# A change to a kernel

A Trainium2 kernel in raw Bass. Each change is traced through the code before it is run; then its result is given, and at the end why.

## The inputs

From the reference program:

~~~python
D_MODEL = 1024
BATCH = 1
SEQ = 2048
DEPTH = 1
CHUNK = 64
HEAD_DIM = 64
SWA_HEADS = 8
SWA_KV_HEADS = 2
SWA_WINDOW = 128
SWA_CHUNKS = SWA_WINDOW // CHUNK
FOX_HEADS = 8
FOX_BLOCK = 128
N_BUCKETS = 32
MAX_DISTANCE = 128
D_FF = 2816
CONV_WIDTH = 3
EPS = 1e-6
SWA_Q = SWA_HEADS * HEAD_DIM
SWA_KV = SWA_KV_HEADS * HEAD_DIM
FOX_W = FOX_HEADS * HEAD_DIM
MIX_WIDTH = SWA_Q + FOX_W
D_IN = SWA_Q + 2 * SWA_KV + 3 * FOX_W + FOX_HEADS
SPLITS = [SWA_Q, SWA_Q + SWA_KV, SWA_Q + 2 * SWA_KV,
          SWA_Q + 2 * SWA_KV + FOX_W, SWA_Q + 2 * SWA_KV + 2 * FOX_W,
          SWA_Q + 2 * SWA_KV + 3 * FOX_W]
kernel_name = "hymba_swa_sink_fox_convffn_sandwich"
_drawn_inputs = setup_inputs
def setup_inputs(seed: int = 0) -> dict:
    key = jax.random.key(seed)
    ks = jax.random.split(key, 16)
    nrm = jax.random.normal
    f32 = jnp.float32
    x = nrm(ks[0], (BATCH, SEQ, D_MODEL), f32)
    w_in = nrm(ks[1], (DEPTH, D_MODEL, D_IN), f32) * D_MODEL ** -0.5
    w_out = nrm(ks[2], (DEPTH, MIX_WIDTH, D_MODEL), f32) * MIX_WIDTH ** -0.5
    swa_sinks = nrm(ks[3], (DEPTH, SWA_HEADS), f32)
    fox_forget_b = (jnp.linspace(1.0, 6.0, FOX_HEADS, dtype=f32)[None, :]
                    + 0.1 * nrm(ks[4], (DEPTH, FOX_HEADS), f32))
    rel_bias_table = 0.5 * nrm(ks[5], (N_BUCKETS, SWA_HEADS), f32)
    pre_attn_g = 1.0 + 0.05 * nrm(ks[6], (DEPTH, D_MODEL), f32)
    post_attn_g = 1.0 + 0.05 * nrm(ks[7], (DEPTH, D_MODEL), f32)
    pre_ffn_g = 1.0 + 0.05 * nrm(ks[8], (DEPTH, D_MODEL), f32)
    post_ffn_g = 1.0 + 0.05 * nrm(ks[9], (DEPTH, D_MODEL), f32)
    w_up = nrm(ks[10], (DEPTH, D_MODEL, 2 * D_FF), f32) * D_MODEL ** -0.5
    conv_w = nrm(ks[11], (DEPTH, CONV_WIDTH, 2 * D_FF), f32) * CONV_WIDTH ** -0.5
    conv_b = 0.01 * nrm(ks[12], (DEPTH, 2 * D_FF), f32)
    w_down = nrm(ks[13], (DEPTH, D_FF, D_MODEL), f32) * D_FF ** -0.5
    return {"x": x, "w_in": w_in, "w_out": w_out, "swa_sinks": swa_sinks,
            "fox_forget_b": fox_forget_b, "rel_bias_table": rel_bias_table,
            "pre_attn_g": pre_attn_g, "post_attn_g": post_attn_g,
            "pre_ffn_g": pre_ffn_g, "post_ffn_g": post_ffn_g,
            "w_up": w_up, "conv_w": conv_w, "conv_b": conv_b, "w_down": w_down}
def setup_inputs(seed=0):
    import zlib
    import numpy as np
    out = dict(_drawn_inputs(seed))
    spreads = {}
    factors = {'swa_sinks': 8.0, 'conv_b': 7.02}
    for name, (base, spread) in spreads.items():
        noise = np.random.default_rng([zlib.crc32(name.encode()), seed]).standard_normal(out[name].shape)
        drawn = base * np.exp(spread * noise) if base else spread * noise
        out[name] = __import__('jax').numpy.asarray(drawn.astype(out[name].dtype))
    for name, factor in factors.items():
        out[name] = (out[name] * factor).astype(out[name].dtype)
    return out
~~~

## The kernel

This version passes the check below. Parts that the changes do not touch are left out, as marked.

~~~python
from contextlib import ExitStack
import numpy as np
import concourse.bass as bass
from concourse import mybir
F32 = mybir.dt.float32
F32R = mybir.dt.float32r
ALU = mybir.AluOpType
ACT = mybir.ActivationFunctionType
AX_X = mybir.AxisListType.X
ds = bass.ds
P = 128
D = 1024
S = 2048
KD = D // P
BLK = 512
NB = S // BLK
ST = BLK // P
HD = 64
H = 8
KVH = 2
CHUNK = 64
NCH = S // CHUNK
NPROJ = (H + 2 * KVH + 3 * H) * HD
NPAN = NPROJ // P
QA, KA, VA = 0, H * HD, (H + KVH) * HD
QB = (H + 2 * KVH) * HD
KB, VB = QB + H * HD, QB + 2 * H * HD
# ... lines 28 to 34 left out
def bucket_table():
    rel = np.arange(-(2 * CHUNK - 1), CHUNK)
# ... lines 37 to 48 left out
    def sb(self, name, shape, dt=F32):
        return self.ctx.enter_context(self.nc.sbuf_tensor(f"{self.name}_{name}", shape, dt))
# ... lines 51 to 59 left out
def three_passes(nc, out, w_hi, w_lo, x_hi, x_lo, start, stop):
    nc.tensor.matmul(out, w_hi, x_hi, start=start, stop=False)
    nc.tensor.matmul(out, w_hi, x_lo, start=False, stop=False)
    return nc.tensor.matmul(out, w_lo, x_hi, start=False, stop=stop)
# ... lines 64 to 73 left out
def project(nc, turns, x, w_in, pre_g, forget_b, onehot, rel_table, ident, projT, F_parts, negF, bias_copies, window_bias):
    PAIR = 2 * CHUNK
    DIST = PAIR + CHUNK - 1
    with ExitStack() as ctx:
# ... lines 78 to 102 left out
        F_scaled_sb = m.sb("F_scaled_sb", [H, S])
        F_split = m.sb("F_split", [H, 2, S], F32R)
# ... lines 105 to 147 left out
        def h_at(tile, n, k):
            return tile[:, (n % 2) * KD + k] if isinstance(n, int) else tile[:, ds((n % 2) * KD + k, 1)].rearrange("p o s -> p (o s)")
        with nc.Block() as block:
            @block.sync
            def _(sp):
# ... lines 153 to 159 left out
                sp.dma_start(bias_copies.rearrange("(h q i) -> h q i", h=H, q=CHUNK),
                             by_distance[:].rearrange("h (o i) -> h o i", o=1).to_broadcast([H, CHUNK, DIST])).then_inc(copies_out, 16)
                sp.wait_ge(copies_out, 16)
                for h in range(H):
                    first = h * CHUNK * DIST + CHUNK - 1
                    rows = bias_copies[first:first + CHUNK * (DIST - 1)].rearrange("(q i) -> q i", q=CHUNK)
                    sp.dma_start(window_bias[h % 2 * CHUNK:(h % 2 + 1) * CHUNK, h // 2], rows[:, 0:PAIR]).then_inc(bias_in, 16)
                with sp.Fori(0, NB) as b:
                    with sp.Fori(0, PAIRS) as j:
                        for p in range(2):
                            sp.wait_ge(w_split, b * NPAN + j * 2 + (p + 1))
                            sp.dma_start(w_raw[:, p], w_view[:, :, ds((j * 2 + p) * P, P)]).then_inc(w_landed[p], 16)
                    for e in range(2):
                        sp.wait_ge(F_scaled, b * 3 + (e + 2))
                        sp.dma_start(F_parts[e][:, ds(b * BLK, BLK)], F_split[:, e, ds(b * BLK, BLK)].bitcast(F32)).then_inc(F_stored, 16)
# ... lines 175 to 177 left out
            def _(pool):
# ... lines 179 to 182 left out
                def rows(b, n):
                    pool.wait_ge(rows_ready, n + 1)
                    pool.dma_start(xr[:], x_blocks[b] if isinstance(b, int) else x_blocks[ds(b, 1)].rearrange("o p t d -> p (o t) d")).then_inc(x_in, 16)
# ... lines 186 to 192 left out
            def _(act):
# ... lines 194 to 203 left out
                def panel(b, j, p):
# ... lines 205 to 207 left out
                    nc.scalar.activation(out_sb[:, p], pp[:, p], ACT.Copy).then_inc(evacuated, 1)
                    act.wait_ge(evacuated, n + 3)
                    act.dma_start(projT[ds((j * 2 + p) * P, P), ds(b * BLK, BLK)], out_sb[:, p]).then_inc(stored[p], 16)
                def high(n, k):
                    act.wait_ge(transposed, n * KD + (k + 1))
                    nc.scalar.activation(h_at(h_hi, n, k), tp[:, k % 2], ACT.Copy, scale=gain[:, k:k + 1]).then_inc(hi_done, 1)
# ... lines 214 to 242 left out
            def _(dve):
# ... lines 244 to 276 left out
                def block_of(b, more):
# ... lines 278 to 289 left out
                    F_cols = ds(b * BLK, BLK)
# ... lines 291 to 297 left out
                    pairs(b, 3, MOVE)
                    dve.wait_ge(F_scaled, b * 3 + 2)
                    nc.vector.tensor_tensor(F_split[:, 1, F_cols], F_scaled_sb[:, F_cols], F_split[:, 0, F_cols].bitcast(F32),
                                            ALU.subtract).then_inc(F_scaled, 1)
                    dve.wait_ge(FT_done, b + 1)
                    nc.vector.tensor_scalar(negF[:, ds(b * ST, ST)].rearrange("p t h -> p (t h)"), pf[:, 0:ST * H], -1.0, None,
                                            ALU.mult).then_inc(negF_done, 1)
                    if more:
                        normalise(b + 1)
                    for j in range(MOVE, PAIRS):
                        for p in range(2):
                            panel(b, j, p)
                            if more:
                                low(b + 1, (j - MOVE) * 2 + p)
                dve.sem_inc(negF_done, 1)
                mean(0)
                normalise(0)
                for k in range(KD):
                    low(0, k)
                dve.wait_ge(const_done, 3)
                with dve.Fori(0, NB - 1) as b:
                    block_of(b, True)
                block_of(NB - 1, False)
            @block.tensor
            def _(pe):
                pe.sem_inc(panel_done, 2)
                pe.wait_ge(table_in, 32)
                nc.tensor.matmul(pp[0:H, 0, 0:DIST], table[:], hot[:], start=True, stop=True).then_inc(picked, 1)
                pe.wait_ge(wf_split, 2)
                def panel(b, j, p):
                    n = b * NPAN + j * 2 + p
                    pe.wait_ge(w_split, n + 3)
                    pe.wait_ge(evacuated, n + 1)
                    for k in range(KD):
                        i = three_passes(nc, pp[:, p], w_hi[:, p, k], w_lo[:, p, k], h_at(h_hi, b, k), h_at(h_lo, b, k),
                                         k == 0, k == KD - 1)
                    i.then_inc(panel_done, 1)
                def transposes(n, k):
                    if k == 0:
                        pe.wait_ge(rows_ready, n + 2)
                    pe.wait_ge(lo_done, n * KD + (k + 1))
                    for t in range(ST):
                        i = nc.tensor.transpose(tp[:, k % 2, t * P:(t + 1) * P], hn[:, t, k * P:(k + 1) * P],
                                                ident[:])
                    i.then_inc(transposed, 1)
                def pairs(b, first, end):
                    with pe.Fori(first, end) as j:
                        for p in range(2):
                            panel(b, j, p)
                def block_of(b, more):
                    pe.wait_ge(lo_done, b * KD + (KD + 2))
                    pe.sem_inc(turns, 1)
                    pairs(b, 0, 1)
                    pe.wait_ge(negF_done, b + 1)
                    for k in range(KD):
                        i = three_passes(nc, pf[0:H, :], f_hi[:, k], f_lo[:, k], h_at(h_hi, b, k), h_at(h_lo, b, k),
                                         k == 0, k == KD - 1)
                    i.then_inc(f_logits, 1)
                    pairs(b, 1, MOVE - 1)
                    pe.wait_ge(F_done, b * 2 + 1)
                    pe.sem_inc(turns, 1)
                    for t in range(ST):
                        i = nc.tensor.transpose(pf[:, t * H:(t + 1) * H], F_sb[:, t * P:(t + 1) * P], ident[0:H, 0:H])
                    i.then_inc(FT_done, 1)
                    pairs(b, MOVE - 1, MOVE)
                    for j in range(MOVE, PAIRS):
                        for p in range(2):
                            if more:
                                transposes(b + 1, (j - MOVE) * 2 + p)
                            panel(b, j, p)
                for k in range(KD):
                    transposes(0, k)
                pe.wait_ge(by_distance_done, 1)
                with pe.Fori(0, NB - 1) as b:
                    block_of(b, True)
                block_of(NB - 1, False)
        m.clear_semaphores()
def window_attention(nc, turns, projT, bias, sinks, ident, oT):
    PAIR = 2 * CHUNK
    U = H // 2
# ... lines 378 to 393 stand in the diff
        s_sb = m.sb("scores_sb", [P, 2, U, PAIR])
        neg_max = m.sb("neg_max", [P, 2, U])
        sink_term = m.sb("sink_term", [P, 2, U])
        row_sum = m.sb("row_sum", [P, 2, U])
        inv_sum = m.sb("inv_sum", [P, 2, U])
        prob = m.sb("prob", [P, 2, U, PAIR])
        pT_hi = m.sb("pT_hi", [P, 2, U * PAIR], F32R)
        pT_lo = m.sb("pT_lo", [P, 2, U * PAIR], F32R)
        o_sb = m.sb("o_sb", [P, U, PAIR])
        ps_s = m.ps("scores", [P, 2, U, PAIR])
        ps_t = m.ps("probT", [P, 2, U * PAIR])
        ps_o = m.ps("o", [P, 2, U * PAIR])
        params_in = m.sem("params_in")
        padded = m.sem("padded")
        k_in = m.sem("k_in")
        q_in = [m.sem(f"q_in{e}") for e in range(2)]
        v_in = m.sem("v_in")
        bias_done = m.sem("bias_done")
        sink_done = m.sem("sink_done")
        q_hi_done = m.sem("q_hi_done")
        k_hi_done = m.sem("k_hi_done")
        qk_split = m.sem("qk_split")
        vT_done = m.sem("vT_done")
        v_copied = m.sem("v_copied")
        v_hi_done = m.sem("v_hi_done")
        v_split = m.sem("v_split")
        scored = m.sem("scored")
        biased = m.sem("biased")
        max_done = m.sem("max_done")
        exp_done = m.sem("exp_done")
        sum_done = m.sem("sum_done")
        inv_done = m.sem("inv_done")
        prob_done = m.sem("prob_done")
        pT_done = m.sem("pT_done")
        pT_hi_done = m.sem("pT_hi_done")
        pT_split = m.sem("pT_split")
        o_done = m.sem("o_done")
        o_copied = m.sem("o_copied")
        stored = m.sem("stored")
        q_src = projT[QA:QA + H * HD].rearrange("(h d) s -> d h s", d=HD)
        k_src = projT[KA:KA + KVH * HD].rearrange("(h d) s -> d h s", d=HD)
        o_dst = oT[0:H * HD].rearrange("(g h d) s -> g d h s", g=KVH, d=HD)
        with nc.Block() as block:
            FIRST, EDGE = -4, 2
            def pipeline(engine, *steps):
                def iteration(i, p):
                    for step, k in steps:
                        if not isinstance(i, int) or 0 <= i * 2 + p + k < NCH:
                            step(i * 2 + (p + k), i + (p + k) // 2, (p + k) % 2)
                for n in range(FIRST, EDGE):
                    iteration(n // 2, n % 2)
                with engine.Fori(EDGE // 2, (NCH - 4) // 2) as i:
                    for p in range(2):
                        iteration(i, p)
                for n in range(NCH - 4, NCH + 1):
# ... lines 449 to 457 stand in the diff
                            sp.dma_start(sink[e * CHUNK:(e + 1) * CHUNK, u:u + 1],
# ... lines 459 to 465 stand in the diff
                nc.gpsimd.memset(vT[:, 0:CHUNK], 0.0).then_inc(padded, 1)
# ... lines 467 to 482 stand in the diff
                    pool.wait_ge(v_hi_done, n + 1)
                    pool.sem_inc(turns, 1)
                    nc.gpsimd.tensor_tensor(v_lo[:, p], v_all[:, ds(n, 1)].rearrange("p o d -> p (o d)"), v_hi[:, p].bitcast(F32),
                                            ALU.subtract).then_inc(v_split, 1)
                pipeline(pool, (low_qk, 4), (split_v, 1))
            @block.vector
            def _(dve):
                for c in range(NCH // 4):
                    dve.wait_ge(vT_done, c + 1)
                    nc.vector.tensor_copy(v_all[:, 4 * c:4 * c + 4].rearrange("p n d -> p (n d)"),
                                          ps_o[:, c % 2]).then_inc(v_copied, 1)
                dve.wait_ge(params_in, 16 * H)
                nc.vector.tensor_scalar(neg_sink[:], sink[:], -1.0, None, ALU.mult).then_inc(sink_done, 1)
                dve.wait_ge(sink_done, 1)
                dve.wait_ge(bias_done, 2)
                dve.sem_inc(biased, 2)
                dve.sem_inc(prob_done, 2)
                dve.sem_inc(pT_split, 2)
                def maxima(n, i, p):
                    dve.wait_ge(scored, n + 3)
                    dve.wait_ge(exp_done, n + 1)
                    with_bias = bias_first if isinstance(n, int) and n == 0 else bias
                    nc.vector.scalar_tensor_tensor(
                        s_sb[:, p].rearrange("p u k -> p (u k)"), ps_s[:, p].rearrange("p u k -> p (u k)"), SCALE,
                        with_bias[:].rearrange("p u k -> p (u k)"), ALU.mult, ALU.add).then_inc(biased, 1)
                    dve.wait_ge(biased, n + 3)
                    nc.vector.tensor_reduce(neg_max[:, p], s_sb[:, p], AX_X, ALU.max, negate=True).then_inc(max_done, 1)
                    dve.wait_ge(max_done, n * 3 + 1)
                    nc.vector.tensor_tensor(neg_max[:, p], neg_max[:, p], neg_sink[:], ALU.min).then_inc(max_done, 1)
                    dve.wait_ge(max_done, n * 3 + 2)
                    nc.vector.tensor_tensor(sink_term[:, p], sink[:], neg_max[:, p], ALU.add).then_inc(max_done, 1)
                def divide(n, i, p):
                    dve.wait_ge(exp_done, n + 3)
                    nc.vector.tensor_tensor(row_sum[:, p], row_sum[:, p], sink_term[:, p], ALU.add).then_inc(sum_done, 1)
                    dve.wait_ge(sum_done, n + 1)
                    nc.vector.reciprocal(inv_sum[:, p], row_sum[:, p]).then_inc(inv_done, 1)
                    dve.wait_ge(inv_done, n + 1)
                    nc.vector.tensor_tensor(prob[:, p], prob[:, p],
                                            inv_sum[:, p].rearrange("p (u o) -> p u o", o=1).to_broadcast([P, U, PAIR]),
                                            ALU.mult).then_inc(prob_done, 1)
                def low(n, i, p):
                    dve.wait_ge(pT_hi_done, n + 1)
                    dve.wait_ge(o_done, n + 1)
# ... lines 526 to 536 stand in the diff
                act.sem_inc(exp_done, 2)
                act.sem_inc(o_copied, 2)
                act.sem_inc(stored, 16 * KVH)
                def high(n, i, p):
                    act.wait_ge(pT_done, n + 3)
                    act.wait_ge(o_done, n + 1)
                    nc.scalar.activation(pT_hi[:, p], ps_t[:, p], ACT.Copy).then_inc(pT_hi_done, 1)
                def exponentials(n, i, p):
                    act.wait_ge(max_done, n * 3 + 3)
                    act.wait_ge(pT_done, n + 1)
                    for u in range(U):
                        nc.scalar.activation(prob[:, p, u], s_sb[:, p, u], ACT.Exp, bias=neg_max[:, p, u:u + 1],
                                             accum_out=row_sum[:, p, u:u + 1])
                    nc.scalar.activation(sink_term[:, p], sink_term[:, p], ACT.Exp).then_inc(exp_done, 1)
                def copy_out(n, i, p):
                    act.wait_ge(o_done, n + 3)
                    if p == 0:
                        act.wait_ge(stored, (i + 1) * (16 * KVH))
                    for g in range(KVH):
                        o = nc.scalar.activation(
                            o_sb[g * HD:(g + 1) * HD, :, p * CHUNK:(p + 1) * CHUNK],
                            ps_o[g * HD:(g + 1) * HD, p, g * U * CHUNK:(g + 1) * U * CHUNK]
                            .rearrange("d (h q) -> d h q", q=CHUNK), ACT.Copy)
                    o.then_inc(o_copied, 1)
                    if p == 1:
                        act.wait_ge(o_copied, n + 3)
# ... lines 563 to 574 stand in the diff
            def _(pe):
                pe.wait_ge(padded, 2)
                pe.wait_ge(v_in, 16)
                for n in range(NCH):
                    bank = n // 4 % 2
                    if n >= 8 and n % 4 == 0:
                        pe.wait_ge(v_copied, n // 4 - 1)
                    i = nc.tensor.transpose(ps_o[:, bank, n % 4 * P:(n % 4 + 1) * P],
                                            vT[:, n * CHUNK:n * CHUNK + PAIR], ident[:])
                    if n % 4 == 3:
                        i.then_inc(vT_done, 1)
                pe.wait_ge(v_copied, NCH // 4)
                pe.sem_inc(scored, 2)
                pe.sem_inc(pT_done, 2)
                pe.sem_inc(o_done, 2)
                def scores(n, i, p):
                    pe.wait_ge(qk_split, n * 2 + 2)
# ... lines 592 to 600 stand in the diff
                    pe.wait_ge(pT_split, n + 1)
                    for u in range(U):
                        t = nc.tensor.transpose(ps_t[:, p, u * PAIR:(u + 1) * PAIR], prob[:, p, u], ident[:])
                    t.then_inc(pT_done, 1)
                def result(n, i, p):
                    pe.wait_ge(v_split, n + 1)
                    pe.wait_ge(pT_split, n + 3)
                    pe.wait_ge(o_copied, n + 1)
                    three_passes(nc, ps_o[:, p], v_hi[:, p], v_lo[:, p], pT_hi[:, p], pT_lo[:, p],
                                 True, True).then_inc(o_done, 1)
                pipeline(pe, (scores, 3), (transposes, 1), (result, 0))
        m.clear_semaphores()
def forgetting_attention(nc, turns, projT, F_parts, negF, ident, oT):
    NT = S // P
    UNITS = [(j, t) for j in range(NB) for t in range(ST * (j + 1))]
    MAXIMA = [(i, c) for i in range(NT) for c in range(i // ST + 1)]
    NU = len(UNITS)
    assert len(MAXIMA) == NU
    LAG = 4
    RING = 5
    AUG = HD + 2
    HALF = S // 2
    PIECES = 4
    with ExitStack() as ctx:
        m = Space(nc, ctx, "fox")
        q_raw = m.sb("q_raw", [P, S])
        k_raw = m.sb("k_raw", [P, S])
        v_raw = m.sb("v_raw", [HD, S])
        q_max = m.sb("q_max", [AUG, 2, S], F32R)
        k_max = m.sb("k_max", [AUG, 2, S], F32R)
        k_hh = m.sb("k_hh", [P, 2, S], F32R)
        q_hl = m.sb("q_hl", [P, 2, S], F32R)
        k_lo1 = m.sb("k_lo1", [AUG, 2, S], F32R)
        q_aug = m.sb("q_aug", [AUG, 2, S], F32R)
        v_hi = m.sb("v_hi", [P, 2, NT, P], F32R)
        v_lo = m.sb("v_lo", [P, 2, NT, P], F32R)
        prob = m.sb("prob", [P, RING, BLK])
        p_hi = m.sb("p_hi", [P, RING, BLK], F32R)
        p_lo = m.sb("p_lo", [P, RING, BLK], F32R)
        mask_f = m.sb("mask_f", [P, 2, P])
        mask = m.sb("mask", [P, 2, P], F32R)
        eye = m.sb("eye", [P, P], F32R)
        part_max = m.sb("part_max", [P, ST, NB])
        neg_max = m.sb("neg_max", [P, ST])
        m_hi = m.sb("m_hi", [ST, NB, P], F32R)
        m_lo = m.sb("m_lo", [ST, NB, P], F32R)
        sum_sb = m.sb("sum_sb", [HD, 2, BLK])
        o_sb = m.sb("o_sb", [HD, 2, BLK])
        ps_s = m.ps("scores", [P, 2, BLK])
        ps_m = m.ps("maxima", [P, 2, BLK])
        ps_o = m.ps("o", [P, 2, BLK])
        ps_v = m.ps("vT", [P, BLK])
        ps_c = m.ps("maxT", [P, BLK])
        made = m.sem("made")
        raw_in = m.sem("raw_in")
        v_in = m.sem("v_in")
        f_in = [m.sem(f"f_in{p}") for p in range(2)]
        max_set = m.sem("max_set")
        hi_set = m.sem("hi_set")
        lo_set = m.sem("lo_set")
        vT_done = m.sem("vT_done")
        v_hi_done = m.sem("v_hi_done")
        v_lo_done = m.sem("v_lo_done")
        scored = m.sem("scored")
        exp_done = m.sem("exp_done")
        hi_done = [m.sem(f"hi_done{e}") for e in range(2)]
        lo_done = m.sem("lo_done")
        weighted = m.sem("weighted")
        max_scored = m.sem("max_scored")
        reduced = m.sem("reduced")
        block_max = m.sem("block_max")
        maxT = m.sem("maxT")
        m_hi_done = m.sem("m_hi_done")
        m_lo_done = m.sem("m_lo_done")
        m_row = [m.sem(f"m_row{j}") for j in range(NB)]
        o_copied = m.sem("o_copied")
        inv_done = m.sem("inv_done")
        o_done = m.sem("o_done")
        stored = [m.sem(f"stored{e}") for e in range(2)]
        nc.disable_value_cache = True
        heads = lambda base: projT[base:base + H * HD].rearrange("(h d) s -> h d s", d=HD)
        q_src, k_src, v_src = heads(QB), heads(KB), heads(VB)
        o_dst = oT[H * HD:2 * H * HD].rearrange("(h d) s -> h d s", d=HD)
        pick = lambda a, h: a[ds(h, 1)].rearrange("o d s -> (o d) s")
        FINISH = {UNITS.index((j, 0)) + LAG: j - 1 for j in range(NB)}
        def finished(h, u, after):
            j = FINISH.get(u - after)
            return None if j is None else (h, j) if j >= 0 else (h - 1, NB - 1) if not (isinstance(h, int) and h == 0) else None
        def maxima_bank(u, alone):
            return ps_s[:, u % 4 - 2] if alone and u % 4 >= 2 else ps_m[:, u % 2]
# ... lines 691 to 696 left out
        def load_raw(sp, h, first):
            source = h if isinstance(h, int) and h < H else h % H
# ... lines 699 to 702 left out
            for e in range(2):
                sp.dma_start(q_raw[e * HD:(e + 1) * HD], pick(q_src, source)).then_inc(raw_in, 16)
                sp.dma_start(k_raw[e * HD:(e + 1) * HD], pick(k_src, source)).then_inc(raw_in, 16)
        def load_F(sp, h, p, first):
            if not first:
                sp.wait_ge(max_scored, (h - 1) * NU)
            sp.dma_start(k_max[HD:AUG, p].bitcast(F32), F_parts[:, ds(h if isinstance(h, int) and h < H else h % H, 1)].rearrange("e o s -> e (o s)")).then_inc(f_in[p], 16)
# ... lines 710 to 740 left out
        with nc.Block() as block:
            @block.sync
            def _(sp):
# ... lines 744 to 755 left out
                def stage(h, p, maxima):
                    first = isinstance(h, int) and h == 0
# ... lines 758 to 776 left out
            def set_pieces(h, p):
                for tile, raw, rows in ((k_hh, k_raw, P), (q_hl, q_raw, P), (q_aug, q_raw, HD)):
# ... lines 779 to 782 left out
            def _(act):
# ... lines 784 to 787 left out
                def ready_max(h, p, pieces, first):
                    for n in pieces:
# ... lines 790 to 795 left out
                        nc.scalar.activation(tile[0:HD, p, cols], raw[0:HD, cols], ACT.Copy).then_inc(max_set, 1)
                def ready_hi(h, p, pieces, first):
                    for n in pieces:
# ... lines 799 to 803 left out
                        nc.scalar.activation(out, raw, ACT.Copy).then_inc(hi_set, 1)
                def values_hi(h, p, c, first):
# ... lines 806 to 808 left out
                    nc.scalar.activation(v_hi[:, p, c * 8:(c + 1) * 8, 0:HD],
                                         ps_v[:].rearrange("p (t d) -> p t d", d=HD), ACT.Copy).then_inc(v_hi_done, 1)
                def copy_out(h, j):
# ... lines 812 to 814 left out
                    nc.scalar.activation(o_sb[:, j % 2], ps_o[0:HD, j % 2], ACT.Copy)
                    nc.scalar.activation(sum_sb[:, j % 2], ps_o[HD:P, j % 2], ACT.Copy).then_inc(o_copied, 1)
# ... lines 817 to 821 left out
                def stage(h, p, maxima):
                    for u, (j, t) in enumerate(UNITS):
# ... lines 824 to 832 left out
                        nc.scalar.activation(prob[:, u % RING, off:], ps_s[:, u % 2, off:], ACT.Exp, scale=SCALE,
                                             bias=negF[:, t, ds(h, 1)]).then_inc(exp_done, 1)
                        if u % 2:
                            act.wait_ge(exp_done, h * NU + (u + 3))
                            act.wait_ge(weighted, h * NU + (u + 1))
                            nc.scalar.activation(p_hi[:, u % RING, off:], prob[:, u % RING, off:], ACT.Copy).then_inc(hi_done[1], 1)
# ... lines 839 to 860 left out
            def _(dve):
# ... lines 862 to 867 left out
                def ready_lo(h, p, pieces):
                    for n in pieces:
                        dve.wait_ge(hi_set, h * 6 + (n + 1))
                        cols = slice(n % 2 * HALF, (n % 2 + 1) * HALF)
                        if n < 2:
                            out, raw, hi = k_lo1[0:HD, p, cols], k_raw[0:HD, cols], k_hh[0:HD, p, cols]
                        else:
                            out, raw, hi = q_hl[HD:P, p, cols], q_raw[HD:P, cols], q_hl[HD:P, p, cols]
# ... lines 876 to 880 left out
                def reduce(h, u, alone=False):
# ... lines 882 to 889 left out
                    if i % ST == ST - 1 and c == j:
                        dve.wait_ge(reduced, h * NU + (u + 3))
                        dve.wait_ge(maxT, h * NB + j) if not (isinstance(h, int) and h == 0 and j == 0) else None
# ... lines 893 to 919 left out
                def stage(h, p, maxima):
                    for u, (j, t) in enumerate(UNITS):
                        off = max(0, t - ST * j) * P
                        if u == 2 and not (isinstance(h, int) and h == 0):
# ... lines 924 to 943 left out
            def _(pe):
# ... lines 945 to 972 left out
                def score(h, p, u):
# ... lines 974 to 979 left out
                    nc.tensor.matmul(ps_s[:, u % 2, off:], k_hh[:, p, t * P:(t + 1) * P],
                                     q_hl[:, p, j * BLK + off:(j + 1) * BLK], start=True, stop=False)
                    i = nc.tensor.matmul(ps_s[:, u % 2, off:], k_lo1[:, p, t * P:(t + 1) * P],
                                         q_aug[:, p, j * BLK + off:(j + 1) * BLK], start=False, stop=r < 0)
                    if r >= 0:
                        i = nc.tensor.matmul(ps_s[:, u % 2, off:off + P], eye[:], mask[:, 1], start=False, stop=True)
# ... lines 986 to 1008 left out
                def stage(h, p, maxima):
                    first = isinstance(h, int) and h == 0
# ... lines 1011 to 1033 left out
def output_projection(nc, x, oT, w_out, post_g, inv2, x1):
    NT = S // P
    with ExitStack() as ctx:
# ... lines 1037 to 1070 left out
        with nc.Block() as block:
            @block.sync
            def _(sp):
# ... lines 1074 to 1077 left out
                with sp.Fori(0, NT // 2) as i:
                    for p in range(2):
                        sp.wait_ge(o_split, i * 2 + (p + 1))
                        sp.dma_start(o_raw[:, p], o_tiles[:, :, ds((i * 2 + p) * P, P)]).then_inc(o_in[p], 16)
                        sp.wait_ge(added, i * 2 + (p + 1))
                        sp.dma_start(x_sb[:, p], x[ds((i * 2 + p) * P, P)]).then_inc(x_in[p], 16)
            @block.gpsimd
            def _(pool):
                nc.gpsimd.memset(minus_half[:], -0.5).then_inc(const_done, 1)
                pool.wait_ge(const_done, 1)
                with pool.Fori(0, NT // 2) as i:
                    for p in range(2):
                        for e in range(2):
                            pool.wait_ge(mean_done, i * 4 + (p * 2 + e + 1))
                            out = inv[:, p, 0:1] if e == 0 else inv2[:, ds(i * 2 + p, 1)]
                            nc.gpsimd.tensor_tensor(out, means[:, p, e:e + 1], minus_half[:], ALU.pow).then_inc(inv_done, 1)
            @block.scalar
            def _(act):
# ... lines 1096 to 1098 left out
                for k in range(KD):
                    act.wait_ge(w_in[k], 16)
                    nc.scalar.activation(w_hi[:, k], w_raw[:, k], ACT.Copy).then_inc(w_hi_done, 1)
                with act.Fori(0, NT // 2) as i:
                    for p in range(2):
# ... lines 1104 to 1108 left out
                        act.dma_start(x1[ds(n * P, P)], y[:, p]).then_inc(stored[p], 16)
# ... lines 1110 to 1151 left out
            def _(pe):
                pe.sem_inc(mixed, 2)
                pe.wait_ge(w_split, KD)
                with pe.Fori(0, NT // 2) as i:
                    for p in range(2):
# ... lines 1157 to 1159 left out
                        for c in range(D // BLK):
                            for k in range(KD):
                                t = three_passes(nc, ps[:, p, c * BLK:(c + 1) * BLK], o_hi[:, p, k], o_lo[:, p, k],
# ... lines 1163 to 1165 left out
def feed_forward(nc, turns, x1, inv2, pre_g, w_up, conv_w, conv_b, w_down, post_g, ident, out):
# ... lines 1167 to 1171 left out
    with ExitStack() as ctx:
# ... lines 1173 to 1232 left out
        with nc.Block() as block:
# ... lines 1234 to 1247 left out
            def _(sp):
                def broadcast(gain):
                    return gain.rearrange("(o n) -> o n", o=1).to_broadcast([P, D])
                def load_up(b, j, s):
                    col = (j * 2 + s // 2) * P + (s % 2) * FF
                    sp.wait_ge(w_split[s], uses_up(b, j, s) + 1)
                    sp.dma_start(w_raw[:, s].rearrange("p (k n) -> p k n", n=P), up_view[:, :, ds(col, P)]).then_inc(w_in[s], 16)
                def body(b, more):
# ... lines 1256 to 1258 left out
                    with sp.Fori(0, J) as j:
                        for p in range(2):
                            s = p + 2
                            sp.wait_ge(w_split[s], uses_down(b, j) + 1)
                            sp.dma_start(w_raw[:, s], down_view[ds(j * 2 + p, 1)].rearrange("o p n -> (o p) n")).then_inc(w_in[s], 16)
# ... lines 1264 to 1281 left out
            def _(pool):
# ... lines 1283 to 1288 left out
                def load_x(n, slot):
                    pool.dma_start(xf[:, slot], x1[ds(n * P, P)]).then_inc(xf_in[slot], 16)
                for t in range(2):
                    load_x(t, t)
                with pool.Fori(0, NB - 1) as b:
# ... lines 1294 to 1297 left out
                    for t in range(ST):
# ... lines 1299 to 1305 left out
                        pool.dma_start(out[ds((b * ST + t) * P, P)], y[:, t]).then_inc(stored, 16)
# ... lines 1307 to 1322 left out
            def _(act):
# ... lines 1324 to 1327 left out
                def load_rows(b):
                    for t in range(ST):
                        act.dma_start(xt[:, t], x1[ds((b * ST + t) * P, P)]).then_inc(x_in[t], 16)
                def rows_hi(n):
                    for t in range(ST):
                        for q in range(2):
                            act.wait_ge(transposed, n * 2 * ST + (t * 2 + q + 1))
                            nc.scalar.activation(h_hi[:, q * 4:q * 4 + 4, t * P:(t + 1) * P],
                                                 ps[:, TBANK + q].rearrange("p (k s) -> p k s", s=P), ACT.Copy).then_inc(h_hi_done, 1)
                def hidden(b, j, p):
# ... lines 1338 to 1341 left out
                    nc.scalar.activation(u[:, p, :, 0:HALO], halo[:, ds(j * 2 + p, 1)].rearrange("p o e h -> p (o e) h"),
                                         ACT.Copy).then_inc(halo_in, 1)
                    for e in range(2):
                        act.wait_ge(w_used[p * 2 + e], uses_up(b, j, p * 2 + e) + 2)
                        nc.scalar.activation(u[:, p, e, HALO:], ps[:, p * 2 + e], ACT.Copy).then_inc(u_copied, 1)
# ... lines 1347 to 1349 left out
                    nc.scalar.activation(halo[:, ds(j * 2 + p, 1)].rearrange("p o e h -> p (o e) h"), u[:, p, :, BLK:],
                                         ACT.Copy).then_inc(halo_out, 1)
                    act.wait_ge(conv, n * 6 + 3)
                    nc.scalar.activation(c[:, 0], c[:, 0], ACT.Gelu_apprx_tanh).then_inc(gelu_done, 1)
                def body(b, more):
# ... lines 1355 to 1363 left out
                    for t in range(ST):
                        row_tile_done(act, b, t)
                        nc.scalar.activation(y[:, t, 0:BLK], ps[:, BANK(t, 0)], ACT.Copy).then_inc(y_act, 1)
# ... lines 1367 to 1375 left out
            def _(dve):
# ... lines 1377 to 1390 left out
                def split_down(b, j, p):
                    n = b * NF + j * 2 + p
                    split(uses_down(b, j), p + 2)
                    nc.vector.tensor_copy(m_hi[:, p], mT[:, ds(j * 2 + p, 1)].rearrange("p o s -> p (o s)")).then_inc(m_hi_done, 1)
                    dve.wait_ge(m_hi_done, n + 1)
                    nc.vector.tensor_tensor(m_lo[:, p], mT[:, ds(j * 2 + p, 1)].rearrange("p o s -> p (o s)"),
                                            m_hi[:, p].bitcast(F32), ALU.subtract).then_inc(m_split, 1)
                def hidden(b, j, p):
                    n = b * NF + j * 2 + p
                    dve.wait_ge(halo_in, n + 1)
                    for e in range(2):
                        col = j * 2 + p + e * NF
                        dve.wait_ge(u_copied, n * 2 + (e + 5))
                        nc.vector.tensor_scalar(c[:, e], u[:, p, e, 2:2 + BLK], taps[:, 2, ds(col, 1)], taps[:, 3, ds(col, 1)],
                                                ALU.mult, ALU.add).then_inc(conv, 1)
                        for i in (1, 0):
                            dve.wait_ge(conv, n * 6 + (e * 3 + 2 - i))
                            nc.vector.scalar_tensor_tensor(c[:, e], u[:, p, e, i:i + BLK], taps[:, i, ds(col, 1)], c[:, e],
# ... lines 1409 to 1411 left out
                    nc.vector.tensor_tensor(mT[:, ds(j * 2 + p, 1)].rearrange("p o s -> p (o s)"), c[:, 0], c[:, 1],
                                            ALU.mult).then_inc(m_done, 1)
                    dve.wait_ge(m_done, n + 3)
                def rows(n):
                    tile = n * ST
                    for t in range(ST):
                        dve.wait_ge(x_in[t], n * 16 + 16)
                        at = inv2[:, t:t + 1] if isinstance(n, int) else inv2[:, ds(tile + t, 1)]
# ... lines 1420 to 1471 left out
            def _(pe):
# ... lines 1473 to 1487 left out
                def body(b, more):
# ... lines 1489 to 1491 left out
                    def up(j, s):
# ... lines 1493 to 1497 left out
                        for k in range(KD):
                            i = three_passes(nc, ps[:, s], w_h[:, k], w_l[:, k], h_hi[:, k], h_lo[:, k],
                                             k == 0, k == KD - 1)
                        i.then_inc(w_used[s], 1)
                    def down(j, first, last):
                        for p in range(2):
                            pe.wait_ge(w_split[p + 2], uses_down(b, j) + 2)
                            pe.wait_ge(m_split, b * NF + j * 2 + (p + 1))
                            for t in range(ST):
                                for c in range(2):
                                    i = three_passes(nc, ps[:, BANK(t, c)], m_hi[:, p, t * P:(t + 1) * P], m_lo[:, p, t * P:(t + 1) * P],
# ... lines 1509 to 1537 left out
def layer(nc, x, w_in, w_out, sinks, forget_b, rel_table, pre_attn_g, post_attn_g, pre_ffn_g, post_ffn_g,
          w_up, conv_w, conv_b, w_down, onehot, out):
    projT = nc.dram_tensor("projT", (NPROJ, S), F32, kind="Internal").ap()
    F_parts = nc.dram_tensor("F_parts", (2, H, S), F32, kind="Internal").ap()
    bias_copies = nc.dram_tensor("bias_copies", (H * CHUNK * (3 * CHUNK - 1),), F32, kind="Internal").ap()
    oT = nc.dram_tensor("oT", (2 * H * HD, S), F32, kind="Internal").ap()
    x1 = nc.dram_tensor("x1", (S, D), F32, kind="Internal").ap()
    turns = nc.alloc_semaphore(name="turns")
    with nc.sbuf_tensor("ident", [P, P], F32) as ident, \
            nc.sbuf_tensor("negF", [P, S // P, H], F32) as negF, \
            nc.sbuf_tensor("inv2", [P, S // P], F32) as inv2, \
            nc.sbuf_tensor("window_bias", [P, H // 2, 2 * CHUNK], F32) as window_bias:
# ... lines 1550 to 1556 left out
def kernel(x, w_in, w_out, swa_sinks, fox_forget_b, rel_bias_table, pre_attn_g, post_attn_g,
# ... lines 1558 to 1571 left out
    out = nc.dram_tensor("out", (S, D), F32, kind="ExternalOutput").ap()
# ... lines 1573 to 1575 left out
~~~

## The check

Each version is built for the chip and then run in the instruction-level simulator with its race detector on. The run must end, and the outputs must be finite and agree with the reference within bounds. A version can fail by a data race, a semaphore race, a deadlock, NaN or inf, wrong values, a read of memory that it has not written, or a refusal by the build. The simulator fills memory that was never written with NaN and refuses most reads of bytes that still belong to an earlier tile.

## Change 1, to the kernel above

~~~diff
--- before.py
+++ after.py
@@ -378,16 +378,15 @@
     PADS = CHUNK + S
     with ExitStack() as ctx:
         m = Space(nc, ctx, "swa")
-        qT = m.sb("qT", [HD, H, S])
-        kT = m.sb("kT", [HD, KVH, PADS])
+        qT = m.sb("qT", [P, H, S])
+        kT = m.sb("kT", [P, KVH, PADS])
         vT = m.sb("vT", [KVH * HD, PADS])
         v_all = m.sb("v_all", [P, NCH, KVH * HD])
         bias_first = m.sb("bias_first", [P, U, PAIR])
         sink = m.sb("sink", [P, U])
         neg_sink = m.sb("neg_sink", [P, U])
-        q_hi = m.sb("q_hi", [HD, 2, H, CHUNK], F32R)
-        q_lo = m.sb("q_lo", [HD, 2, H, CHUNK], F32R)
-        k_hi = m.sb("k_hi", [HD, 2, KVH, PAIR], F32R)
+        q_hl = m.sb("q_hl", [P, 2, H, CHUNK], F32R)
+        k_hh = m.sb("k_hh", [P, 2, KVH, PAIR], F32R)
         k_lo = m.sb("k_lo", [HD, 2, KVH, PAIR], F32R)
         v_hi = m.sb("v_hi", [P, 2, KVH * HD], F32R)
         v_lo = m.sb("v_lo", [P, 2, KVH * HD], F32R)
@@ -449,9 +448,10 @@
                     iteration(n // 2, n % 2)
             @block.sync
             def _(sp):
-                sp.dma_start(kT[:, :, CHUNK:], k_src).then_inc(k_in, 16)
-                sp.dma_start(qT[:, :, 0:BLK], q_src[:, :, 0:BLK]).then_inc(q_in[0], 16)
                 sp.dma_start(vT[:, CHUNK:], projT[VA:VA + KVH * HD]).then_inc(v_in, 16)
+                for e in range(2):
+                    sp.dma_start(kT[e * HD:(e + 1) * HD, :, CHUNK:], k_src).then_inc(k_in, 16)
+                    sp.dma_start(qT[e * HD:(e + 1) * HD, :, 0:BLK], q_src[:, :, 0:BLK]).then_inc(q_in[0], 16)
                 with nc.allow_non_contiguous_dma(reason="sinks, broadcast"):
                     for u in range(U):
                         for e in range(2):
@@ -459,7 +459,9 @@
                                          sinks[2 * u + e:2 * u + e + 1].rearrange("(o n) -> o n", o=1)
                                          .to_broadcast([CHUNK, 1])).then_inc(params_in, 16)
                 for b in range(1, NB):
-                    sp.dma_start(qT[:, :, b * BLK:(b + 1) * BLK], q_src[:, :, b * BLK:(b + 1) * BLK]).then_inc(q_in[1], 16)
+                    for e in range(2):
+                        sp.dma_start(qT[e * HD:(e + 1) * HD, :, b * BLK:(b + 1) * BLK],
+                                     q_src[:, :, b * BLK:(b + 1) * BLK]).then_inc(q_in[1], 16)
             @block.gpsimd
             def _(pool):
                 nc.gpsimd.memset(kT[:, :, 0:CHUNK], 0.0).then_inc(padded, 1)
@@ -467,16 +469,20 @@
                 nc.gpsimd.tensor_copy(bias_first[:], bias[:]).then_inc(bias_done, 1)
                 pool.wait_ge(bias_done, 1)
                 nc.gpsimd.memset(bias_first[:, :, 0:CHUNK], MASKED).then_inc(bias_done, 1)
+                pool.wait_ge(bias_done, 2)
                 pool.wait_ge(v_copied, NCH // 4)
                 def low_qk(n, i, p):
+                    if not (isinstance(n, int) and n < 4):
+                        pool.wait_ge(v_split, n - 3)
                     pool.wait_ge(q_hi_done, n + 1)
                     pool.wait_ge(k_hi_done, n + 1)
                     pool.sem_inc(turns, 1)
-                    nc.gpsimd.tensor_tensor(q_lo[:, p], qT[:, :, ds(n * CHUNK, CHUNK)], q_hi[:, p].bitcast(F32),
+                    nc.gpsimd.tensor_tensor(q_hl[HD:P, p], qT[HD:P, :, ds(n * CHUNK, CHUNK)], q_hl[HD:P, p].bitcast(F32),
                                             ALU.subtract).then_inc(qk_split, 1)
-                    nc.gpsimd.tensor_tensor(k_lo[:, p], kT[:, :, ds(n * CHUNK, PAIR)], k_hi[:, p].bitcast(F32),
+                    nc.gpsimd.tensor_tensor(k_lo[:, p], kT[0:HD, :, ds(n * CHUNK, PAIR)], k_hh[0:HD, p].bitcast(F32),
                                             ALU.subtract).then_inc(qk_split, 1)
                 def split_v(n, i, p):
+                    pool.wait_ge(qk_split, (min(n + 3, NCH - 1) if isinstance(n, int) else n + 3) * 2 + 2)
                     pool.wait_ge(o_done, n + 1)
                     pool.sem_inc(turns, 1)
                     nc.gpsimd.tensor_copy(v_hi[:, p], v_all[:, ds(n, 1)].rearrange("p o d -> p (o d)")).then_inc(v_hi_done, 1)
@@ -526,11 +532,11 @@
                     nc.vector.tensor_tensor(pT_lo[:, p], ps_t[:, p], pT_hi[:, p].bitcast(F32), ALU.subtract).then_inc(pT_split, 1)
                 def high_q(n, i, p):
                     if isinstance(n, int) and n == 0:
-                        dve.wait_ge(q_in[0], 16)
+                        dve.wait_ge(q_in[0], 32)
                     if isinstance(n, int) and n == EDGE + 3:
-                        dve.wait_ge(q_in[1], 16 * (NB - 1))
+                        dve.wait_ge(q_in[1], 32 * (NB - 1))
                     dve.wait_ge(scored, n + 1)
-                    nc.vector.tensor_copy(q_hi[:, p], qT[:, :, ds(n * CHUNK, CHUNK)]).then_inc(q_hi_done, 1)
+                    nc.vector.tensor_copy(q_hl[:, p], qT[:, :, ds(n * CHUNK, CHUNK)]).then_inc(q_hi_done, 1)
                 pipeline(dve, (divide, 1), (low, 0), (high_q, 4), (maxima, 3))
             @block.scalar
             def _(act):
@@ -563,12 +569,12 @@
                         for g in range(KVH):
                             act.dma_start(o_dst[g][:, :, ds(i * PAIR, PAIR)],
                                           o_sb[g * HD:(g + 1) * HD]).then_inc(stored, 16)
-                act.wait_ge(k_in, 16)
+                act.wait_ge(k_in, 32)
                 act.wait_ge(padded, 2)
                 def high_k(n, i, p):
                     act.wait_ge(scored, n + 1)
                     act.sem_inc(turns, 1)
-                    nc.scalar.activation(k_hi[:, p], kT[:, :, ds(n * CHUNK, PAIR)], ACT.Copy).then_inc(k_hi_done, 1)
+                    nc.scalar.activation(k_hh[:, p], kT[:, :, ds(n * CHUNK, PAIR)], ACT.Copy).then_inc(k_hi_done, 1)
                 pipeline(act, (high, 0), (exponentials, 2), (high_k, 4), (copy_out, -1))
                 act.wait_ge(stored, 16 * KVH * (NCH // 2 + 1))
             @block.tensor
@@ -592,9 +598,10 @@
                     pe.wait_ge(biased, n + 1)
                     for u in range(U):
                         g = u * 2 // (H // KVH)
-                        t = three_passes(nc, ps_s[:, p, u], q_hi[:, p, 2 * u:2 * u + 2].rearrange("d h q -> d (h q)"),
-                                         q_lo[:, p, 2 * u:2 * u + 2].rearrange("d h q -> d (h q)"),
-                                         k_hi[:, p, g], k_lo[:, p, g], True, True)
+                        nc.tensor.matmul(ps_s[:, p, u], q_hl[:, p, 2 * u:2 * u + 2].rearrange("d h q -> d (h q)"),
+                                         k_hh[:, p, g], start=True, stop=False)
+                        t = nc.tensor.matmul(ps_s[:, p, u], q_hl[0:HD, p, 2 * u:2 * u + 2].rearrange("d h q -> d (h q)"),
+                                             k_lo[:, p, g], start=False, stop=True)
                     t.then_inc(scored, 1)
                 def transposes(n, i, p):
                     pe.wait_ge(prob_done, n + 3)
~~~

### Trace

1. The hunks in order.
 - Allocation: `qT` and `kT` grow from HD to P partitions. `q_hi` and `q_lo` become one `q_hl` [P, 2, H, CHUNK]. `k_hi` becomes `k_hh` [P, 2, KVH, PAIR]. `k_lo` keeps HD rows.
 - Sync queue: `vT` loads first. `kT` and `qT` load once per partition half, on `k_in`, `q_in[0]` and `q_in[1]`.
 - Pool: a wait on `bias_done` 2, a wait on `v_split` in `low_qk`, a wait on `qk_split` in `split_v`, and new operands for the two subtractions.
 - Vector: waits of 32 and 32 * (NB - 1), and a copy of all 128 partitions into `q_hl`.
 - Scalar: a wait of 32 on `k_in`, and a copy into `k_hh`.
 - Tensor: three 64-row passes into `ps_s[:, p, u]` become a 128-row matmul and a 64-row matmul.

2. Space. Fewer partitions still reserve their bytes on all 128, so widening rows adds nothing. Per partition `q_hl` takes 2*8*64*4 = 4096 bytes where `q_hi` and `q_lo` took 8192. The total falls by 4 KiB. Closed.

3. Loads. Are both halves written before the first read? For e = 0 and 1, `kT[e * HD:(e + 1) * HD, :, CHUNK:]` covers partitions 0-63 and 64-127, columns 64 to 2111. `memset(kT[:, :, 0:CHUNK], 0.0)` fills columns 0 to 63 on all 128 partitions. The DMA and the memset are disjoint. `k_in` receives 2*16 = 32, and Scalar waits for 32 and for `padded` 2 before any `high_k`. `q_in[0]` receives 32, which is the wait at n = 0. `q_in[1]` receives 3 blocks * 2 * 16 = 96, and 32 * (NB - 1) = 96. Each wait demands the full sum of its semaphore, so one DMA's partial increments cannot stand in for another's. This meets the warning in the Trainium skill's page "DMA: Bandwidth & Descriptors" on shared DMA semaphores.

4. When is the `q_in[1]` wait met? `high_q` has offset 4. Static iterations m = -4..1 give n = 0..5, so `n == EDGE + 3` is met at m = 1 as a Python int. The first block holds chunks 0 to 7. The loop m = 2..27 starts at n = 6, after the wait. Pool's read of `qT[HD:P]` follows `q_hi_done` n + 1, which follows these waits. Its read of `kT[0:HD]` follows `k_hi_done` in the same way. Closed.

5. Contents of `q_hl`. Vector writes high parts on all 128 partitions. Pool computes `qT[HD:P] - q_hl[HD:P]` into `q_hl[HD:P]`, leaving low parts in partitions 64-127. Output and input coincide element for element, and all three operands start at partition 64. Could Vector's copy land after Pool's write? Pool waits `q_hi_done` n + 1. The copy for n is the (n+1)th increment, so it is complete. For `k_lo`, all operands start at partition 0 and have shape [64, 2, 128]. Operands are in SBUF, legal for Pool. Each Q7 core touches only its own partitions.

6. Reuse of slot p by chunk n. `scored` starts at 2, so `scored` >= n + 1 means chunks up to n - 2 have been scored. For n = 6 the wait is 7: 2 plus chunks 0..4. Chunk 4 used the same slot. PE waited `qk_split` n*2+2 for chunk 4, 10, which covers both Pool subtractions of chunks 0..4. Thus Vector's overwrite of `q_hl[:, 0]` follows Pool's in-place write and PE's reads. Scalar's overwrite of `k_hh[:, 0]` follows Pool's read in the same way. Pool's overwrite of `k_lo[:, p]` follows through `k_hi_done`. At n = 0 and 1 the waits of 1 and 2 are met by the preset. Closed.

7. Can the new `v_split` wait deadlock? Pool runs `low_qk(m + 4)` then `split_v(m + 1)`. `v_split` has no preset in the printed lines.
 - m = -4..-1: n = 0..3, no wait. `split_v(0)` runs at m = -1.
 - m = 0: n = 4 waits 1, supplied by `split_v(0)`.
 - m = 2: n = 6 waits 3, supplied by `split_v(0..2)`, the last of them at m = 1.
 - m = 27: n = 31 waits 28, supplied by `split_v(0..27)`.
 Every producer stands earlier on the same queue.

8. Can the `qk_split` wait in `split_v` be too high?
 - n = 0, at m = -1: (3)*2+2 = 8. `low_qk(0..3)` gives 4*2 = 8.
 - n = 3, at m = 2: 14. `low_qk(0..6)` gives 14.
 - n = 28, at m = 27 in the loop: 31*2+2 = 64, the whole total.
 - n = 29, 30, 31, at m = 28..30: `min` caps at 31, giving 64 again.
 No wait exceeds what precedes it. PE waits on the same count at n*2+2; Pool alone raises it, two per chunk, and both increments are needed.

9. Does waiting for completion here close a cycle across engines? `low_qk` completion needs from other engines only `q_hi_done` and `k_hi_done`, already awaited ahead of `split_v` on this queue. `split_v(m)` completion needs `o_done` m + 1 and `v_hi_done`, also already awaited. The new waits therefore add no foreign dependency. `bias_done` 2 is raised by Pool's own memset just before the wait.

10. Matmul operands. The first has `q_hl[:, p, 2u:2u+2]`, 128 by 128, against `k_hh[:, p, g]`, 128 by 128. It sums q_hi*k_hi over partitions 0-63 and q_lo*k_hi over 64-127. The second has `q_hl[0:HD]` against `k_lo[:, p, g]`, K = 64, giving q_hi*k_lo. That is the old three products. The g index is unchanged: u = 0, 1 give 0 and u = 2, 3 give 1.

11. Accumulation and banks. Each slot of `ps_s` is 4*128*4 = 2048 bytes, one bank. The pair for u is start then accumulate, finished before u + 1 starts, so a later clear of has_written bits cuts no open group. Do the 128-row and 64-row matmuls form different row tiles racing into one bank? The Trainium skill's page "TensorE: Matmul & The Clock Gate" states that MATMULs start and end in program order. The 64-row one sits at partition 0, inside the rows the full-array one uses, so they are not disjoint row tiles. The skill does not describe mixing these two sizes in one group explicitly, so a small doubt remains. `then_inc` sits on the last matmul of u = 3.

12. Leftover names. The printed lines use no `q_hi`, `q_lo` or `k_hi` tile after the change; `q_hi_done` and `k_hi_done` remain as semaphores. `vT` loading earlier changes only issue order; PE still waits `v_in` 16 and `padded` 2.

13. Weighing. No fault was found in counts, contents, coverage or space. The riskiest new access is Pool's in-place write of `q_hl[HD:P, p]` between Vector's copy and PE's read. It is closed by `pool.wait_ge(q_hi_done, n + 1)` before it and `pe.wait_ge(qk_split, n * 2 + 2)` after it, and by `dve.wait_ge(scored, n + 1)` for reuse. The forecast is that the version passes.

Verdict before the run: it passes the check (chance of passing: 92 in 100).

### Result

The version passed the check.

## Why change 1 passed

A near version failed with a data race:

~~~text
RaceCondition: Serialization hazard (Pool instruction with Q7 core 0 reading SBUF partitions 64-79 then Pool instruction with Q7 core 4 reading SBUF partitions 64-79): the earlier instruction is Pool instruction #30 and engine Pool is only synchronized with Pool instructions through #27 when the current instruction issues; two Q7 cores both reading, or both writing, the same 16 SBUF partitions at the same time can corrupt data and hang the Pool engine (seen on trn2 hardware). Make the Pool engine wait for the earlier instruction's completion before it issues the current one.
Earlier instruction:
[cut]
~~~

From that version to this one:

~~~diff
--- before.py
+++ after.py
@@ -470,6 +470,9 @@
                 pool.wait_ge(bias_done, 1)
                 nc.gpsimd.memset(bias_first[:, :, 0:CHUNK], MASKED).then_inc(bias_done, 1)
+                pool.wait_ge(bias_done, 2)
                 pool.wait_ge(v_copied, NCH // 4)
                 def low_qk(n, i, p):
+                    if not (isinstance(n, int) and n < 4):
+                        pool.wait_ge(v_split, n - 3)
                     pool.wait_ge(q_hi_done, n + 1)
                     pool.wait_ge(k_hi_done, n + 1)
@@ -480,4 +483,5 @@
                                             ALU.subtract).then_inc(qk_split, 1)
                 def split_v(n, i, p):
+                    pool.wait_ge(qk_split, (min(n + 3, NCH - 1) if isinstance(n, int) else n + 3) * 2 + 2)
                     pool.wait_ge(o_done, n + 1)
                     pool.sem_inc(turns, 1)
~~~

The new risk is a change of start partition between Pool instructions. `q_hl[HD:P, p]` starts at 64, so Q7 core 0 serves partitions 64-79. `v_all` in `split_v` starts at 0, so core 4 serves 64-79. The message gives the deciding rule: two cores must not both read, or both write, the same 16 partitions at once. The Trainium skill's GPSIMD page adds that consecutive Pool instructions are no barrier between cores.

The near version lacks three waits. Its message, core 0 reading and then core 4, likely names the q subtraction followed by `nc.gpsimd.tensor_copy(v_hi[:, p], ...)`. The `qk_split` wait in `split_v` orders that pair: 8 at n = 0, 64 at the end, each time every `low_qk` issued so far.

The reverse order, `v_lo` and then the next q subtraction, is ordered by `pool.wait_ge(v_split, n - 3)`. At n = 4 it waits for 1, which is `split_v(0)`, the one just before. Removing that wait alone is not run. Inside `low_qk` the q subtraction uses 64-127 and the k subtraction 0-63, so they share no partitions. The `bias_done` 2 wait covers the setup operations starting at 0; `q_hi_done` already implies it, since Vector waits `bias_done` 2 first.

On a chip. No chip run of this version is shown, and a pass in the simulator leaves that open.

The trace in hindsight. The forecast was right, but the trace missed the hazard that the new waits exist for. Step 5 is false: "Each Q7 core touches only its own partitions." Core 0 serves 64-79 for the operand starting at 64, and core 4 serves 64-79 for one starting at 0. Step 13 therefore named the in-place write as the riskiest access, though the near version failed on two reads of 64-79. Steps 7 and 8 did recount the two waits correctly (1, 3, 28 and 8, 14, 64), but only against deadlock; those same counts cover every earlier conflicting Pool instruction. Step 11's doubt about mixing 128-row and 64-row matmuls is settled for the simulator only. The pass agrees with the counts in steps 3, 4 and 6.

To carry over. When a Pool operand is moved to start at partition 64 beside Pool instructions that start at 0, work out which Q7 core serves each 16 partitions in each instruction, and require a completion wait between neighbours, in both orders, wherever different cores read, or write, the same ones.
